# A change to a kernel

A Trainium2 kernel in Tile. Each change is traced through the code before it is run; then its result is given, and at the end why.

## The inputs

From the reference program:

~~~python
D_MODEL = 1024
BATCH = 1
SEQ = 512
DEPTH = 2
N_MIXERS = 2
N_HEADS = 16
HEAD_DIM = D_MODEL // N_HEADS
Q_BLOCK = 128
SSM_GROUP = 16
N_GROUPS = D_MODEL // SSM_GROUP
STATE = 64
D_FF = ((8 * D_MODEL // 3 + 127) // 128) * 128
CONV_W = 3
N_ATTN = (DEPTH + 1) // 2
N_SSM = DEPTH // 2
EPS = 1e-6
DT_MIN = 1e-3
DT_MAX = 1e-1
kernel_name = "hybrid_stickbreak_s5_convffn_adaln"
_drawn_inputs = setup_inputs
def setup_inputs(seed: int = 0) -> dict:
    key = jax.random.key(seed)
    ks = iter(jax.random.split(key, 40))
    nrm = lambda shape, std: jax.random.normal(next(ks), shape, jnp.float32) * std
    D, G, P, H, F = D_MODEL, N_GROUPS, STATE, SSM_GROUP, D_FF
    n_idx = jnp.arange(P, dtype=jnp.float32)
    inp = {}
    inp["x"] = nrm((BATCH, SEQ, D), 1.0)
    inp["c"] = nrm((BATCH, D), 1.0)
    inp["norm_mix"] = 1.0 + nrm((DEPTH, D), 0.02)
    inp["norm_ffn"] = 1.0 + nrm((DEPTH, D), 0.02)
    inp["w_mod"] = nrm((DEPTH, D, 6 * D), 0.5 * D ** -0.5)
    inp["b_mod"] = nrm((DEPTH, 6 * D), 0.02)
    inp["w_qkv"] = nrm((N_ATTN, D, 3 * D), D ** -0.5)
    inp["w_o_attn"] = nrm((N_ATTN, D, D), D ** -0.5)
    inp["w_in_ssm"] = nrm((N_SSM, D, D), D ** -0.5)
    inp["a_re"] = -0.5 + nrm((N_SSM, G, P), 0.01)
    inp["a_im"] = math.pi * n_idx + nrm((N_SSM, G, P), 0.01)
    inp["log_dt"] = jax.random.uniform(next(ks), (N_SSM, G), jnp.float32,
                                       math.log(DT_MIN), math.log(DT_MAX))
    inp["b_re"] = nrm((N_SSM, G, P, H), (2 * H) ** -0.5)
    inp["b_im"] = nrm((N_SSM, G, P, H), (2 * H) ** -0.5)
    inp["c_re"] = nrm((N_SSM, G, H, P), (2 * P) ** -0.5 * 4.0)
    inp["c_im"] = nrm((N_SSM, G, H, P), (2 * P) ** -0.5 * 4.0)
    inp["d_skip"] = nrm((N_SSM, D), 1.0)
    inp["w_glu"] = nrm((N_SSM, D, D), D ** -0.5)
    inp["b_glu"] = nrm((N_SSM, D), 0.02)
    inp["w_o_ssm"] = nrm((N_SSM, D, D), D ** -0.5)
    inp["w_up"] = nrm((DEPTH, D, 2 * F), D ** -0.5)
    inp["conv_w"] = nrm((DEPTH, CONV_W, 2 * F), CONV_W ** -0.5)
    inp["conv_b"] = nrm((DEPTH, 2 * F), 0.02)
    inp["w_down"] = nrm((DEPTH, F, D), F ** -0.5)
    inp["norm_out"] = 1.0 + nrm((D,), 0.02)
    inp["w_fin"] = nrm((D, 2 * D), 0.5 * D ** -0.5)
    inp["b_fin"] = nrm((2 * D,), 0.02)
    return inp
def setup_inputs(seed=0):
    import zlib
    import numpy as np
    out = dict(_drawn_inputs(seed))
    spreads = {}
    factors = {'norm_mix': 8.0,
     'norm_ffn': 7.087,
     'a_re': 64.0,
     'b_im': 2.688,
     'c_im': 2.677,
     'b_glu': 64.0,
     'conv_b': 7.45,
     'norm_out': 8.333,
     'b_re': 2.978,
     'c_re': 2.949,
     'b_fin': 2.902}
    for name, (base, spread) in spreads.items():
        noise = np.random.default_rng([zlib.crc32(name.encode()), seed]).standard_normal(out[name].shape)
        drawn = base * np.exp(spread * noise) if base else spread * noise
        out[name] = __import__('jax').numpy.asarray(drawn.astype(out[name].dtype))
    for name, factor in factors.items():
        out[name] = (out[name] * factor).astype(out[name].dtype)
    return out
~~~

## The kernel

This version passes the check below. Parts that the changes do not touch are left out, as marked.

~~~python
import math
from contextlib import ExitStack, contextmanager
import concourse.bass as bass
import concourse.tile as tile
from concourse import mybir
F32 = mybir.dt.float32
F32R = mybir.dt.float32r
BF16 = mybir.dt.bfloat16
I32 = mybir.dt.int32
AF = mybir.ActivationFunctionType
ALU = mybir.AluOpType
PSUM = bass.MemoryType.PSUM
DRAM = bass.MemoryType.DRAM
P = 128
T = 512
D = 1024
KD = D // P
F = 2816
NF = F // P
NH = 16
HD = 64
NG = 64
NPAIR = NG // 2
GROUPS = (8, 8, 6)
CH = 8
NC = T // CH
EPS = 1e-6
NW = 5
MIDK = 1
STATK = 0
HEADK = 6
HEADS = (1, 2)
HEADB = (3, 2)
# ... lines 34 to 40 stand in the diff
NHOLD = 2
APIN = 7
FILL = (7, 8, 13, 16)
FILL0 = (8, 10, 12, 14)
FILL7 = (6, 9, 12, 15)
TST = (0, 2, 3)
FINK = 5
FINV = 1
FINA = 8
FINS = 8
FINT = 1
FINL = 1
FORD = (0, 1, 2, 3, 4, 5, 6, 7)
FINC = 512
# ... lines 55 to 61 left out
QK = 'kq'
BGA = 3
# ... lines 64 to 66 left out
_COLS = [("c0", KD), ("norm_mix", 2 * KD), ("norm_ffn", 2 * KD), ("b_mod", 96), ("norm_out", KD),
         ("b_fin", 16), ("b_glu", KD), ("conv_w", 2 * 3 * 2 * NF), ("conv_b", 2 * 2 * NF),
         ("d_skip", KD), ("log_dt", NPAIR), ("a_re", NPAIR), ("a_im", NPAIR)]
_OFF = {}
# ... lines 71 to 74 left out
NSMALL = _n
NMOD = _OFF["conv_w"]
OUT_SHAPE = (2, D * T // 2)
def trunk(tc, I, out, tap=lambda *a: None):
    with ExitStack() as ctx:
        _trunk(ctx, tc, I, out, tap)
def _trunk(ctx, tc, I, out, tap):
    nc = tc.nc
    V, S, G, PE, SP = nc.vector, nc.scalar, nc.gpsimd, nc.tensor, nc.sync
    def pool(name, bufs=1, **kw):
        return ctx.enter_context(tc.tile_pool(name=name, bufs=bufs, **kw))
    cp = pool("const")
    wp = pool("wp")
    xp = pool("xp")
    hp_ = pool("hp")
    np_ = pool("np")
    mm = pool("mm", 6, space=PSUM)
    aux = pool("aux", 2, space=PSUM)
    dram = pool("dram", space=DRAM)
    def bank(p=None, name="ps"):
        p = p or mm
        return p.tile([P, 512], F32, tag="b", name=name)
    x = [xp.tile([P, T], F32, tag=f"x{k}", name=f"x{k}") for k in range(KD)]
    small = cp.tile([P, NSMALL], F32, tag="small", name="small")
    consts = cp.tile([P, 272], F32, tag="consts", name="consts")
# ... lines 100 to 116 stand in the diff
    def sm(name, i=0, n=KD):
        o = _OFF[name] + i
        return small[:, o:o + n]
    pin = {"head": []}
    line = {}
    def follow(eng, fn):
        with tc.issue_after(line[eng].ins) if eng in line else ExitStack():
            line[eng] = fn()
        return line[eng]
    def load_w(src, n=D, name="w", own=None, lined=False):
        raw = wp.tile([P, D], F32, tag="wraw", bufs=3, name=name + "_r")
        if isinstance(own, list):
            pin["load"] = SP.dma_start(raw, src)
            cols = slice(0, D // 2), slice(D // 2, D)
            for q, cs in enumerate(cols):
                pe_pin(S.activation(own[q], raw[:, cs], AF.Copy))
            for q, cs in enumerate(cols):
                pe_pin(V.tensor_tensor(own[2 + q], raw[:, cs], own[q].bitcast(F32), ALU.subtract))
            return own[:2], own[2:]
        if own:
            wh, wl = (own.tile([P, D], F32R, tag=name + g, name=name + g) for g in ("_h", "_l"))
        else:
            wh = wp.tile([P, D], F32R, tag="wH", bufs=NW, name=name + "_h")
            wl = wp.tile([P, D], F32R, tag="wL", bufs=NW, name=name + "_l")
        pin["load"] = SP.dma_start(raw[:, :n], src)
        order = follow if lined else lambda eng, fn: fn()
        order("S", lambda: S.activation(wh[:, :n], raw[:, :n], AF.Copy))
        pin["split"] = order("V", lambda: V.tensor_tensor(wl[:, :n], raw[:, :n], wh[:, :n].bitcast(F32), ALU.subtract))
        return wh, wl
    def mm3(ps, lhs, rhs, start, stop, pinned=False):
        (ah, al), (bh, bl) = lhs, rhs
        ins = PE.matmul(ps, ah, bh, start=start, stop=False)
        if pinned:
            tc.keep_in_program_order(ins)
        PE.matmul(ps, ah, bl, start=False, stop=False)
        PE.matmul(ps, al, bh, start=False, stop=stop)
    def head_w(srcs, nm):
        hx = ExitStack()
        own = hx.enter_context(tc.tile_pool(name=f"hw{nm}", bufs=1, side="right", reuse_waits="tile"))
        return hx, [load_w(src, name=f"{nm}{q}", own=own if q < 2 else None) for q, src in enumerate(srcs)]
    def wk(w, k):
        if isinstance(w[0], list):
            return tuple(half[k // 4][:, k % 4 * P:(k % 4 + 1) * P] for half in w)
        return w[0][:, k * P:(k + 1) * P], w[1][:, k * P:(k + 1) * P]
    raw = cp.tile([P, 112], F32, tag="modraw", name="modraw")
    mod = cp.tile([P, 112], F32, tag="mod", name="mod")
    G.memset(raw, 0.0)
    def gemv_step(col, pinned=True, w=None, load=True, lined=False, queue=SP):
        if w is None:
            w = gvp.tile([P, D], F32, tag="wg", bufs=2, name=f"wg{col}")
        if load:
            queue.dma_start(w, I["w_modT"][col * P:(col + 1) * P, :])
        mul = lambda: V.scalar_tensor_tensor(w, w, 1.0, cact, ALU.mult, ALU.mult, accum_out=raw[:, col:col + 1])
        ins = follow("V", mul) if lined else mul()
        if pinned and not lined:
            tc.keep_in_program_order(ins)
# ... lines 173 to 175 left out
    def mcol(l, v, j):
        return l * 48 + v * 8 + j
# ... lines 178 to 182 left out
    def bg(n, pinned=True, lined=False, queue=SP):
        while n > 0 and bgq:
            c, f = bgq.pop(0)
            if c is None:
                gemv_fin(f)
            else:
                gemv_step(c, pinned, lined=lined, queue=queue)
                n -= 1
        if bgq and bgq[0][0] is None:
            gemv_fin(bgq.pop(0)[1])
# ... lines 193 to 196 left out
    HALF = (slice(0, T // 2), slice(T // 2, T))
    FULL = slice(0, T)
    def new_acc():
        return np_.tile([P, T], F32, tag="acc", bufs=1, name="acc")
    def acc_sq(acc, k, cr=FULL):
        if k == 0:
            S.activation(acc[:, cr], x[0][:, cr], AF.Square)
        else:
            sq = np_.tile([P, T], F32, tag="sq", bufs=2, name="sq")
            S.activation(sq[:, cr], x[k][:, cr], AF.Square)
            V.tensor_tensor(acc[:, cr], acc[:, cr], sq[:, cr], ALU.add)
    def rstd_new(acc):
        return dict(acc=acc, ps=bank(aux, "stat"), dg=np_.tile([P, T], F32, tag="dg", bufs=1, name="dg"), bc={})
    def pe_pin(ins):
        tc.keep_in_program_order(ins)
    def sqrt_table():
        warm = np_.tile([P, 64], F32, tag="warm", bufs=1, name="warm")[:, 0:1]
        tc.keep_in_program_order(S.activation(warm, ones[:, 0:1], AF.Sqrt))
    def rstd_y(R, cr, pinned=False, more=(), between=lambda: None):
        t0, t1 = cr.start // P, cr.stop // P
        ps = R["ps"]
        parts = [R["acc"]] + list(more)
        for q, part in enumerate(parts):
            if q:
                between()
            for i in range(t0, t1):
                ins = PE.matmul(ps[:, i:i + 1], part[:, i * P:(i + 1) * P], ones[:, 0:1], start=q == 0 and (i == t0 or len(parts) == 1), stop=q == len(parts) - 1 and (i == t1 - 1 or q == 0))
                if pinned:
                    pe_pin(ins)
        v, sd, y, t = (np_.tile([P, 4], F32, tag=g, bufs=2, name=g)[:, :t1 - t0] for g in ("nv", "nsd", "ny", "ntm"))
        R["nsd"] = S.activation(sd, ps[:, t0:t1], AF.Sqrt, bias=epst, scale=1.0 / D)
        V.tensor_scalar(v, ps[:, t0:t1], 1.0 / D, EPS, ALU.mult, ALU.add)
        V.reciprocal(y, sd)
        V.tensor_tensor(t, y, y, ALU.mult)
        V.scalar_tensor_tensor(t, v, -0.5, t, ALU.mult, ALU.mult)
        V.scalar_tensor_tensor(y, t, 1.5, y, ALU.add, ALU.mult)
        return y
    def rstd_stat(R, cr, pinned=False):
        t0, t1 = cr.start // P, cr.stop // P
        dg = R["dg"]
# ... lines 237 to 240 left out
    def rstd_bc(R, cr, pl, pinned=False):
        bc = bank(pl, "rbc")
# ... lines 243 to 246 left out
    def new_h():
        hh = [hp_.tile([P, T], F32R, tag=f"hH{k}", name=f"hH{k}") for k in range(KD)]
        hl = [hp_.tile([P, T], F32R, tag=f"hL{k}", name=f"hL{k}") for k in range(KD)]
# ... lines 250 to 252 left out
    def norm_tile(h, k, bc, a, b, cr=FULL, pinned=False, first=None, mid=None):
        n = cr.stop - cr.start
        t = np_.tile([P, T], F32, tag="nt1", bufs=2, name="nt1")[:, :n]
        u = np_.tile([P, T], F32, tag="nt2", bufs=1, name="nt2")[:, :n]
        for part in HALF if cr == FULL and isinstance(bc, dict) else (cr,):
            src = bc[part.start] if isinstance(bc, dict) else bc
            pin["nt"] = V.tensor_tensor(t[:, part.start - cr.start:part.stop - cr.start], x[k][:, part], src[:, part], ALU.mult)
        hh, hl = h[0][k][:, cr], h[1][k][:, cr]
        hf = hh.bitcast(F32)
        keep = pe_pin if pinned else lambda ins: None
        keep(pin["nt"])
        if first:
            first()
        act = S.activation(hh, t, AF.Identity, bias=b[:, k:k + 1], scale=a[:, k:k + 1])
        keep(act)
        aff = S.activation(u, t, AF.Identity, bias=b[:, k:k + 1], scale=a[:, k:k + 1])
        keep(aff)
        if mid:
            mid()
        dve = V.tensor_tensor(hl, u, hf, ALU.subtract)
        keep(dve)
        pin["head"].append([act, aff, dve])
    def head_mm(R, h, a, b, hd):
        pin["head"] = []
        todo = [(k, HALF[0]) for k in range(HEADK)] + [(k, HALF[1]) for k in range(HEADK)] + [(k, FULL) for k in range(HEADK, KD)]
        made = 0
        for n, (k, cr) in enumerate(todo):
            while made < (min(n + 3, HEADK) if cr == HALF[0] else n + 1):
                norm_tile(h, todo[made][0], R["bc"], a, b, todo[made][1])
# ... lines 282 to 289 left out
    def behind_head(pins=None):
        with ExitStack() as st:
            for ins in pin["head"][-1] if pins is None else pins:
                st.enter_context(tc.issue_after(ins.ins))
            yield
    def resid(mt, ps, gate, cr, acc2, perm, lined=False):
# ... lines 296 to 299 left out
        add = lambda: V.scalar_tensor_tensor(xs, pv, gate, xs, ALU.mult, ALU.add)
# ... lines 301 to 303 left out
    def out_proj(wsrc, rhs, gcol, acc2, nm, tail=TAIL, perm=False, n=D, after=lambda: None, part=(), last=None, head=None, getw=None, step=lambda: None, early={}):
# ... lines 305 to 310 left out
        def run(ps, w, cr, mid={}, k0=0, pinned=False):
# ... lines 312 to 339 left out
        R = rstd_new(acc2)
        ca, cb = HALF
        for mt, w, ps in ws:
            run(ps, w, ca, pinned=True)
            resid(mt, ps, gate(mt), ca, acc2, perm)
        for q, (mt, w, ps) in enumerate(ws):
            mid = {}
# ... lines 347 to 360 left out
    def ffn(l, R, prep=None, last=None, hook=lambda: None):
# ... lines 362 to 365 left out
        with ExitStack() as fc:
            fp = fc.enter_context(tc.tile_pool(name=f"ffn{l}", bufs=1, reuse_waits="tile"))
            todo = []
# ... lines 369 to 374 left out
            def split_next(lined=True):
                if todo:
                    src, n, nm = todo.pop(0)
# ... lines 378 to 382 left out
            def conv(i, s, ps):
                mt = s * NF + i
                ca = fp.tile([P, T], F32, tag=f"ca{s}", bufs=2, name=f"ca{s}")
                cw = _OFF["conv_w"] + l * 3 * 2 * NF + mt
                cb = _OFF["conv_b"] + l * 2 * NF + mt
# ... lines 388 to 390 left out
                    follow("V", lambda: V.scalar_tensor_tensor(ca[:, q:], ps[:, :T - q], tapw[2 - q], ca[:, q:], ALU.mult, ALU.add))
# ... lines 392 to 399 left out
                follow("V", lambda: V.tensor_tensor(m, ga, cv, ALU.mult))
# ... lines 401 to 404 left out
                follow("V", lambda: V.tensor_tensor(gl, m, gh.bitcast(F32), ALU.subtract))
# ... lines 406 to 415 left out
            for gi, gn in enumerate(GROUPS):
# ... lines 417 to 420 left out
                if gi == 0:
# ... lines 422 to 425 left out
                    for q in range(4):
                        with behind_head(pin["head"][HEADW[q]]):
                            split_next(False)
                    pin["prep"] = [pin["split"]]
# ... lines 430 to 433 left out
                for i in range(i, i0 + gn):
                    av = []
                    for s in range(2):
                        w, ps = take(), bank(name=f"up{l}_{i}_{s}")
                        for k in range(KD):
                            mm3(ps, wk(w, k), (h[0][k], h[1][k]), k == 0, k == KD - 1)
                        av.append(ps)
                    gs.append(unit_out(i, i - i0, av, split_next))
                    if l or i - i0 < (8, 0, 3)[gi]:
                        bg(BGU if l else 1, lined=True)
                    pace(11.0)
                def after():
                    if l == 0 and gi < 2:
                        bg(1, lined=True)
                    pace(5.4)
                head = None
                if gi == 2 and prep:
                    while step():
                        pass
                    head = [I["w_in"][bi * P:(bi + 1) * P, :] for bi in range(4)], "win"
                R2 = out_proj(lambda mt: I["w_down"][(l * KD + mt) * P:(l * KD + mt + 1) * P, i0 * P:(i0 + gn) * P], gs, mcol(l, 5, 0),
                         acc2 if gi == 2 else None, f"dn{l}_{gi}_", tail=TAIL + (FINT if last else 0), n=gn * P, after=after, last=last if gi == 2 else None, head=head,
                         getw=lambda mt: take(), step=split_next)
                i0 += gn
            while step():
                pass
        return R2
    def attention(acc):
        with ExitStack() as av_, ExitStack() as ac:
# ... lines 463 to 607 stand in the diff
            ap = ac.enter_context(tc.tile_pool(name="attn", bufs=1, reuse_waits="tile"))
            kz = [[ap.tile([P, T], F32R, tag=f"kz{b}{h2}", name=f"kz{b}{h2}") for h2 in range(2)] for b in range(2)]
            for b in range(2):
                for h2 in range(2):
                    G.memset(kz[b][h2][(1 - h2) * HD:(2 - h2) * HD].bitcast(F32), 0.0)
            with behind_head([last_load]):
                SP.dma_start(sV[0:1, :].rearrange("o (a b) -> (o a) b", a=16), kz[0][0][HD:HD + 16, :D // 16].bitcast(F32))
            vs = [otile(i, f"vs{i}") for i in range(8)]
            for i in range(8):
                nb, tt = divmod(i, 4)
                SP.dma_start(sV[1 + tt * P:1 + (tt + 1) * P, nb * 512:(nb + 1) * 512], vn[:, tt, nb * 512:(nb + 1) * 512])
            for i in range(8):
                nb, tt = divmod(i, 4)
                SP.dma_start(vs[i], sV[tt * P:(tt + 1) * P, nb * 512:(nb + 1) * 512])
            def v_diff(i, order):
                nb, tt = divmod(i, 4)
                dst = vn[:, tt, nb * 512:(nb + 1) * 512]
                order("V", lambda: V.tensor_tensor(dst, dst, vs[i], ALU.subtract))
            scale = HD ** -0.5
            oT = [None] * 8
# ... lines 628 to 634 stand in the diff
            def proj(pr, todo=None):
                units, r = [], [None, None]
# ... lines 637 to 643 stand in the diff
                        else:
                            todo.append(lambda: evict(s, ps))
                def evict(s, ps):
                    lo, hi = slice(0, HD), slice(HD, P)
                    if s:
                        kl = kz[pr % 2]
                        st = [ap.tile([P, T], F32R, tag=g, bufs=2, name=f"{g}{pr}") for g in ("kA", "kB")]
                    else:
                        st = [np_.tile([P, T], F32, tag=g, bufs=2, name=f"q_{g}{pr}").bitcast(F32R) for g in ("sq", "nt1")]
                    heads = ((st[0], lo, hi), (st[1], hi, lo))
                    for t, own, other in heads:
                        order("S", lambda: S.activation(t[own], ps[own], AF.Copy))
                        if s:
                            order("S", lambda: S.activation(t[other], ps[own], AF.Copy))
                    for h2, (t, own, other) in enumerate(heads):
                        order("V", lambda: V.tensor_tensor(kl[h2][own] if s else t[other], ps[own], t[own].bitcast(F32), ALU.subtract))
                    r[s] = st + kl if s else st
                for nm in QK:
                    s, w, ps = "qk".index(nm), qkw[pr, nm], bank(name=f"{nm}{pr}")
                    units += [lambda s=s, w=w, ps=ps, k=k: unit(s, w, ps, k) for k in range(KD)]
                return units
            def z_row(pr, i, order=free):
                qs, ks = qk[pr]
                if i == 0:
                    wts[pr] = [[None] * 4 for _ in range(2)]
# ... lines 669 to 671 left out
                for h2 in range(2):
                    z = bank(mm if (i, h2) in ZM else aux, f"z{pr}_{i}_{h2}")
                    q = qs[h2][:, i * P:(i + 1) * P]
                    pe_pin(PE.matmul(z[:, :m], q, ks[h2][:, :m], start=True, stop=False))
                    pe_pin(PE.matmul(z[:, :m], q, ks[2 + h2][:, :m], start=False, stop=True))
                    zs.append(z)
                for h2 in range(2):
                    om = ap.tile([P, T], F32, tag="om", bufs=OMB, name="om")
                    order("S", lambda: S.activation(om[:, :n], zs[h2][:, :n], AF.Sigmoid, scale=-scale))
# ... lines 681 to 713 left out
            def window(pr, units, fill=FILL, hooks={}):
                n, done = len(units), 0
                pv = pr - 1
                for st, share in enumerate(fill):
# ... lines 718 to 730 left out
                    if pr < 8 and st < 4:
                        z_row(pr, st)
                    if st in hooks:
                        hooks[st]()
                for u in units[done:]:
                    u()
            def wsrc(mt):
                return I["w_oa"][mt * P:(mt + 1) * P, :]
            def middle(pr, gemvs, split, own=lambda k: None):
                todo, pv = [], pr - 1
                units = proj(pr + 1, todo)
                work = lambda q: bg(gemvs[q], lined=True, queue=G)
                def run(a, b):
                    for u in units[a:b]:
# ... lines 745 to 755 left out
                todo[0]()
                split[1]()
                run(8, 13)
                own(0)
                av(pv, (0, 1), follow)
                t_grp(pv, 2, follow)
                z_row(pr, 2, follow)
                own(1)
                run(13, 16)
                todo[1]()
                av(pv, (2, 3), follow)
                z_row(pr, 3, follow)
# ... lines 768 to 779 stand in the diff
                        evict()
                    for i in range(2, 8):
                        v_diff(i, follow)
            part = []
            window(0, proj(1), FILL0)
            with behind_head([last_load]):
                bg(BGA, queue=G)
            for nm in QK:
                qk_load(2, nm)
            for pr in range(1, 6):
                middle(pr, (2, 1, 1) if pr > 1 else (0, 1, 1), [lambda nm=nm: qk_load(pr + 2, nm, True) for nm in QK])
            oh, ol = [None] * KD, [None] * KD
            def o_tiles(k):
                oh[k], ol[k] = (hp_.tile([P, T], F32R, tag=f"h{g}{k}", name=f"o{g}{k}") for g in "HL")
            def o_split(k, order=follow):
                o_tiles(k)
                order("S", lambda: S.activation(oh[k], oT[k], AF.Copy))
                order("V", lambda: V.tensor_tensor(ol[k], oT[k], oh[k].bitcast(F32), ALU.subtract))
            def out_w(mt):
                part.append([load_w(wsrc(mt), name=f"wo{mt}", lined=True), None])
# ... lines 800 to 805 left out
            def wo_unit(mt, k):
                if not k:
                    part[mt][1] = bank(name=f"wo{mt}")
                if oh[k] is None:
                    o_split(k)
                mm3(part[mt][1], wk(part[mt][0], k), (oh[k], ol[k]), k == 0, False, APIN < 8)
# ... lines 812 to 814 left out
            with behind_head([pin["scan"]]):
                bg(4, False)
            early = {mt: load_w(wsrc(mt), name=f"wo{mt}", lined=True) for mt in (3, 4)}
            def half_w(mt, tags):
                early[mt] = load_w(wsrc(mt), name=f"wo{mt}", own=[otile(q, f"wo{mt}_{i}").bitcast(F32R) for i, q in enumerate(tags)])
# ... lines 820 to 822 left out
            R = out_proj(wsrc, list(zip(oh, ol)), mcol(0, 2, 0), acc2, "wo", part=[(w, ps, 7) for w, ps in part], early=early,
                         head=([up_src(0, q, s) for q in range(2) for s in range(2)], "upo"))
# ... lines 825 to 831 left out
    def ssm_prep(fc):
        pp = fc.enter_context(tc.tile_pool(name="prep", bufs=1, reuse_waits="tile"))
        E = G
        def cmul(orr, oi, ar, ai, br, bi, t1, t2, e=E):
# ... lines 836 to 843 left out
        def gen():
# ... lines 845 to 848 left out
            pt_ = tc1.enter_context(tc.tile_pool(name="prept", bufs=1, reuse_waits="tile"))
            def v32(tag, n=NPAIR, dt=F32):
                return pt_.tile([P, n], dt, tag=tag, name=tag)
            def expo(dst, src):
# ... lines 853 to 860 left out
                cs = [1 / 5040, 1 / 720, 1 / 120, 1 / 24, 1 / 6, 0.5, 1.0]
# ... lines 862 to 932 left out
            HP = NPAIR // 2
            for hb in range(2):
                ps_ = slice(hb * HP, (hb + 1) * HP)
                tb = pt_.tile([P, 2, HP, NC], F32, tag="tb", name="tb")
                tt = pt_.tile([P, 2, HP, 32], F32, tag="tt", name="tt")
# ... lines 938 to 952 left out
            pb = tc2.enter_context(tc.tile_pool(name="prepb", bufs=1, reuse_waits="tile"))
            kza = pb.tile([P, 2, 112 + P], F32, tag="kz", name="kz")
# ... lines 955 to 1008 left out
                bc = pb.tile([P, 2, 4, 16], F32, tag="bc", name="bc")
# ... lines 1010 to 1054 left out
    sV = dram.tile([T + 1, D], F32, tag="sV", name="sV")
    def ssm(R):
# ... lines 1057 to 1059 left out
        with ExitStack() as zc:
# ... lines 1061 to 1063 left out
            with ExitStack() as sc:
# ... lines 1065 to 1068 left out
                    d["R"] = tp.tile([P, 2, 256], F32, tag="pR", bufs=2, name="pR")
# ... lines 1070 to 1073 left out
                    d["T"] = tp.tile([P, 8, P], F32, tag="pT", bufs=2, name="pT")
# ... lines 1075 to 1090 left out
                def mm(*q, **kw):
# ... lines 1092 to 1108 left out
                def st_scan(bi):
# ... lines 1110 to 1119 left out
                    R = d["R"]
# ... lines 1121 to 1136 left out
                    st = d["st"] = sts[bi % 2]
# ... lines 1138 to 1141 left out
                def st_out(bi):
                    d = blk[bi]
                    u, st = d["u"], d["st"]
# ... lines 1145 to 1190 left out
                for s_ in range(2, 10):
# ... lines 1192 to 1205 left out
                    if s_ >= 8:
                        with behind_head([pin["comb"]]):
                            bg(4, False)
                    run(100)
                gw, g5 = glu_w(NGLU), bank(aux, name=f"glu{NGLU}")
                for k in range(KD - 1):
                    mm3(g5, wk(gw, k), (zh[0][k], zh[1][k]), k == 0, False, True)
                glu_units(KD - 1)
                run(100)
                mm3(g5, wk(gw, KD - 1), (zh[0][KD - 1], zh[1][KD - 1]), False, True, True)
# ... lines 1216 to 1218 left out
            for mt in range(KD):
                if mt < len(gb):
                    ps = gb[mt]
                else:
                    w = glu_w(mt)
                    ps = bank(name=f"glu{mt}")
                    for k in range(KD):
                        mm3(ps, wk(w, k), (zh[0][k], zh[1][k]), k == 0, k == KD - 1)
                sg = gp.tile([P, T], F32, tag="sg", bufs=2, name="sgl")
                S.activation(sg, ps, AF.Sigmoid, bias=sm("b_glu", mt, 1))
                V.tensor_tensor(sg, sg, zf[mt], ALU.mult)
                gh = gp.tile([P, T], F32R, tag=f"gzH{mt}", name=f"gzH{mt}")
                gl = gp.tile([P, T], F32R, tag=f"gzL{mt}", name=f"gzL{mt}")
                S.activation(gh, sg, AF.Copy)
                V.tensor_tensor(gl, sg, gh.bitcast(F32), ALU.subtract)
                gz.append((gh, gl))
                if mt >= len(gb):
                    bg(2)
            acc2 = new_acc()
            R = out_proj(lambda mt: I["w_os"][mt * P:(mt + 1) * P, :], gz, mcol(1, 2, 0), acc2, "wos", perm=True, after=lambda: bg(min(1, sum(q[0] is not None for q in bgq) - 24)),
                         head=([up_src(1, q, s) for q in range(2) for s in range(2)], "uph"))
        return R
# ... lines 1241 to 1266 stand in the diff
    R = ffn(0, R, prep=ssm_prep)
    for k in range(KD):
        tap(f"x2_{k}", x[k])
    R = ssm(R)
    for k in range(KD):
        tap(f"x3_{k}", x[k])
    b = mod[:, mcol(2, 0, 0):mcol(2, 0, 0) + KD]
    H = T // 2
    out_t = out[0].rearrange("(d t) -> d t", t=H)
    out_n = out[1].rearrange("(t d) -> t d", d=D)
    with ExitStack() as fctx:
        F_ = {}
        def hook():
            bg(1000)
            gctx.close()
            op = F_["op"] = fctx.enter_context(tc.tile_pool(name="fin", bufs=1, side="right", reuse_waits="tile"))
            F_["a"] = scale_of("norm_out", 0, mcol(2, 1, 0))
            sF = dram.tile([D], F32, tag="sF", name="sF")
            SP.dma_start(sF.rearrange("(k p) -> p k", p=P), b)
            F_["brow"] = op.tile([P, D], F32, tag="brow", name="brow")
            SP.dma_start(F_["brow"], sF.rearrange("(o d) -> o d", o=1).to_broadcast([P, D]))
        ca, cb = HALF
        def last(R):
            op, a, brow = F_["op"], F_["a"], F_["brow"]
            bcs = op.tile([P, H], F32, tag="bcs", name="bcs")
            bci = S.activation(bcs, R["bc"][0][:, ca], AF.Copy)
            sq = op.tile([P, T], F32, tag="sq", name="sq7")
            sqi = V.tensor_tensor(sq[:, cb], x[KD - 1][:, cb], x[KD - 1][:, cb], ALU.mult)
            xa = [op.tile([P, H], F32, tag=f"xa{k}", name=f"xa{k}") for k in range(KD)]
            for k in range(KD - 1):
                G.tensor_scalar(xa[k], x[k][:, cb], a[:, k:k + 1], 0.0, ALU.mult, ALU.add)
            S.activation(xa[KD - 1], x[KD - 1][:, cb], AF.Copy, scale=a[:, KD - 1:KD])
            pt = [bank(name=f"fin{q}") for q in range(4)]
            def tr(ks):
                for k in ks:
                    for tt in range(2):
# ... lines 1303 to 1310 left out
                        V.tensor_tensor(t, x[k][:, ca], R["bc"][0][:, ca], ALU.mult)
# ... lines 1312 to 1320 left out
            for q in [(1, n - 1)] + [(tt, c) for tt in range(2) for c in range(n) if (tt, c) != (1, n - 1)]:
                tt, c = q
                cs = slice(c * FINC, (c + 1) * FINC)
                src = pt[2 * tt + c * FINC // 512][:, c * FINC % 512:c * FINC % 512 + FINC]
                o = op.tile([P, FINC], F32, tag="on", bufs=2 * n, name="fn")
# ... lines 1326 to 1331 left out
        ffn(1, R, last=last, hook=hook)
def _layout(i):
# ... lines 1334 to 1346 left out
    small = {
# ... lines 1348 to 1407 left out
~~~

## The check

Each version is built for the chip and then run in the instruction-level simulator with its race detector on. The run must end, and the outputs must be finite and agree with the reference within bounds. A version can fail by a data race, a semaphore race, a deadlock, NaN or inf, wrong values, a read of memory that it has not written, or a refusal by the build. The simulator fills memory that was never written with NaN and refuses most reads of bytes that still belong to an earlier tile. Tile gives a tile its slot at its first write; tiles of one tag take their slots in the order in which the code first writes them, while other ready work may be reordered; a deadlock over slots is found when the kernel is built.

## Change 1, to the kernel above

~~~diff
--- before.py
+++ after.py
@@ -34,7 +34,9 @@
 HEADW = (4, 8, 11, 13)
 UPRE = 12
 NACC = 6
-NIDLE = (5, 2, 2, 8, 4)
+NIDLE = (5, 5, 4)
+KLATE = 5
+VDVE = (2, 5, 7)
 USTG = (6, 7)
 BGU = 2
 PACE = 6.0
@@ -100,17 +102,13 @@
     gctx = ExitStack()
     gvp = gctx.enter_context(tc.tile_pool(name="gemv", bufs=1, side="right"))
     cact = gvp.tile([P, D], F32, tag="cact", name="cact")
-    crow = wp.tile([P, D], F32, tag="wraw", bufs=3, name="crow")[0:1, :]
-    SP.dma_start(crow, I["c"])
-    crows = wp.tile([P, D], F32, tag="wraw", bufs=3, name="crows")
-    for k in range(KD):
-        SP.dma_start(x[k], I["xT"][k * P:(k + 1) * P, :])
+    crow = wp.tile([P, D], F32, tag="wraw", bufs=3, name="crow")
+    SP.dma_start(crow, I["c"].to_broadcast([P, D]))
     ident = consts[:, 0:128]
     maskf = consts[:, 128:256]
     delta = consts[:, 256:272]
     ones = cp.tile([P, P], F32, tag="ones", name="ones")
     V.memset(ones, 1.0)
-    V.memset(crows, 0.0)
     epst = cp.tile([P, 1], F32, tag="epst", name="epst")
     V.memset(epst, EPS)
     maskb = cp.tile([P, T], BF16, tag="maskb", name="maskb")
@@ -463,145 +461,226 @@
             vp = av_.enter_context(tc.tile_pool(name="attnv", bufs=1, reuse_waits="tile"))
             otile = lambda i, nm: vp.tile([P, T], F32, tag=f"o{i}", name=nm)
             wgs = vp.tile([P, 4, D], F32, tag="vn", name="wgs")
+            use = [(1, k) for k in range(KLATE)] + [(0, k) for k in range(KLATE)] + [(v, k) for k in range(KLATE, KD) for v in (1, 0)]
+            slot = {q: wgs[:, n % 4, :] for n, q in enumerate(use)}
             def wload(v, k):
                 c = mcol(0, v, k)
-                pe_pin(SP.dma_start(wgs[:, (2 * k + 1 - v) % 4, :], I["w_modT"][c * P:(c + 1) * P, :]))
+                pin["load"] = SP.dma_start(slot[v, k], I["w_modT"][c * P:(c + 1) * P, :])
+                pe_pin(pin["load"])
+            raws = {}
+            def vload(k):
+                raws[k] = wp.tile([P, D], F32, tag="wraw", bufs=3, name=f"wv{k}_r")
+                pin["load"] = SP.dma_start(raws[k], I["w_v"][k * P:(k + 1) * P, :])
+                pe_pin(pin["load"])
+            def xload(k, queue=SP):
+                pe_pin(queue.dma_start(x[k], I["xT"][k * P:(k + 1) * P, :]))
+            xload(0, G)
+            G.dma_start(small[:, :NMOD], I["small"][:, :NMOD])
+            xload(1, G)
             wload(1, 0)
-            SP.dma_start(consts, I["consts"])
-            SP.dma_start(small[:, :NMOD], I["small"][:, :NMOD])
-            wload(0, 0)
-            a = cp.tile([P, KD], F32, tag="Amix0", name="Amix0")
-            def loads(k):
-                for v in (1, 0):
-                    wload(v, k)
-                raw = wp.tile([P, D], F32, tag="wraw", bufs=3, name=f"wv{k}_r")
-                pin["load"] = SP.dma_start(raw, I["w_v"][k * P:(k + 1) * P, :])
-                pe_pin(pin["load"])
-                return raw
-            def high(k):
-                w = [wp.tile([P, D], F32R, tag=f"w{g.upper()}", bufs=NW, name=f"wv{k}_{g}") for g in "hl"]
-                pe_pin(S.activation(w[0], raws[k], AF.Copy))
-                return w
-            def gv_mul(v, k):
-                gemv_step(mcol(0, v, k), True, wgs[:, (2 * k + 1 - v) % 4, :], False)
+            vload(0)
+            wload(1, 1)
+            xload(2)
+            vload(1)
+            xload(3)
+            wload(1, 2)
+            xload(4)
+            vload(2)
+            xload(5)
+            wload(1, 3)
+            xload(6)
+            vload(3)
+            xload(7)
+            pe_pin(SP.dma_start(consts, I["consts"]))
+            wload(1, 4)
+            vload(4)
+            pe_pin(SP.dma_start(small[:, NMOD:], I["small"][:, NMOD:]))
+            for k in range(3):
+                wload(0, k)
+            vload(5)
+            wload(0, 3)
+            wload(0, 4)
+            wload(1, 5)
+            vload(6)
+            wload(0, 5)
+            wload(1, 6)
+            vload(7)
+            for q in use[-3:]:
+                wload(*q)
+            last_load = pin["load"]
+            a, ab, ar, c0 = (cp.tile([P, KD], F32, tag=g, name=g) for g in ("Amix0", "ab", "ar", "c0t"))
+            b = mod[:, 0:KD]
+            pe_pin(V.scalar_tensor_tensor(ab, sm("b_mod", mcol(0, 1, 0)), 1.0, sm("norm_mix", 0), ALU.add, ALU.mult))
             def gv(v, k):
-                gv_mul(v, k)
-                gv_act(v, k)
-            def gv_act(v, k):
-                c = mcol(0, v, k)
-                pe_pin(S.activation(mod[:, c:c + 1], raw[:, c:c + 1], AF.Identity, bias=sm("b_mod", c, 1)))
-                if v:
-                    gain(k)
+                gemv_step(mcol(0, v, k), True, slot[v, k], False)
             def gain(k):
-                wn = sm("norm_mix", k, 1)
-                pe_pin(S.activation(a[:, k:k + 1], mod[:, mcol(0, 1, k):mcol(0, 1, k) + 1], AF.Identity, bias=wn, scale=wn))
-            def prods(k, w):
-                for i in vo:
-                    nb, tt = divmod(i, 4)
-                    mm3(vb[i], (h[0][k][:, tt * P:(tt + 1) * P], h[1][k][:, tt * P:(tt + 1) * P]),
-                        (w[0][:, nb * 512:(nb + 1) * 512], w[1][:, nb * 512:(nb + 1) * 512]), k == 0, k == KD - 1, k == 0)
-            R = rstd_new(acc)
-            R["bc"] = {0: bank(aux, "rbc"), T // 2: bank(name="rbc")}
-            rb = np_.tile([P, T], F32, tag="sq", bufs=2, name="rb")
-            raw0 = wp.tile([P, D], F32, tag="wraw", bufs=3, name="wv0_r")
-            pe_pin(SP.dma_start(raw0, I["w_v"][0:P, :]))
-            raws = {1: loads(1)}
-            SP.dma_start(small[:, NMOD:], I["small"][:, NMOD:])
-            wv0 = [wp.tile([P, D], F32R, tag=f"w{g.upper()}", bufs=NW, name=f"wv0_{g}") for g in "hl"]
-            idle = pin["idle"]
-            gv_mul(1, 0)
-            idle(NIDLE[2])
-            y = rstd_y(R, FULL, True)
-            gv_act(1, 0)
-            idle(NIDLE[3])
-            def dg(cr):
-                for i in range(cr.start // P, cr.stop // P):
-                    dst = R["dg"][:, i * P:(i + 1) * P]
-                    if cr.start:
-                        G.tensor_scalar(dst, ident, y[:, i:i + 1], 0.0, ALU.mult, ALU.add)
-                    else:
-                        pe_pin(S.activation(dst, ident, AF.Copy, scale=y[:, i:i + 1]))
-            def rbc(cr):
-                pe_pin(PE.matmul(R["bc"][cr.start][:, cr], ones, R["dg"][:, cr], start=True, stop=True))
-            def high0(q):
-                cs = slice(q * 512, (q + 1) * 512)
-                pe_pin(S.activation(wv0[0][:, cs], raw0[:, cs], AF.Copy))
-            def low0(q):
-                cs = slice(q * 512, (q + 1) * 512)
-                pe_pin(V.tensor_tensor(wv0[1][:, cs], raw0[:, cs], wv0[0][:, cs].bitcast(F32), ALU.subtract))
+                c = mcol(0, 1, k)
+                pe_pin(S.activation(a[:, k:k + 1], raw[:, c:c + 1], AF.Identity, bias=ab[:, k:k + 1], scale=sm("norm_mix", k, 1)))
+            def shift(k):
+                pe_pin(S.activation(b[:, k:k + 1], raw[:, k:k + 1], AF.Identity, bias=sm("b_mod", k, 1)))
             h = new_h()
-            nt = np_.tile([P, T], F32, tag="nt1", bufs=2, name="nt1_0")
-            af = np_.tile([P, T], F32, tag="nt2", bufs=1, name="nt2_0")
-            def norm0(cr):
-                pe_pin(V.tensor_tensor(nt[:, cr], x[0][:, cr], R["bc"][cr.start][:, cr], ALU.mult))
-            def affine0(cr):
-                for dst in (h[0][0], af):
-                    pe_pin(S.activation(dst[:, cr], nt[:, cr], AF.Identity, bias=mod[:, 0:1], scale=a[:, 0:1]))
-            def rest0(cr):
-                pe_pin(V.tensor_tensor(h[1][0][:, cr], af[:, cr], h[0][0][:, cr].bitcast(F32), ALU.subtract))
-            ca, cb = HALF
-            vo = (0, 1, 4, 5, 2, 3, 6, 7)
+            wv = {}
+            def high(k, q=None):
+                cs = slice(0, D) if q is None else slice(q * 512, (q + 1) * 512)
+                if not q:
+                    wv[k] = [wp.tile([P, D], F32R, tag=f"w{g.upper()}", bufs=NW, name=f"wv{k}_{g}") for g in "hl"]
+                pe_pin(S.activation(wv[k][0][:, cs], raws[k][:, cs], AF.Copy))
+            def low(k, q=None):
+                cs = slice(0, D) if q is None else slice(q * 512, (q + 1) * 512)
+                pe_pin(V.tensor_tensor(wv[k][1][:, cs], raws[k][:, cs], wv[k][0][:, cs].bitcast(F32), ALU.subtract))
+            def xa_high(k):
+                pe_pin(S.activation(h[0][k], x[k], AF.Copy, scale=a[:, k:k + 1]))
+            def xa_low(k):
+                pe_pin(V.scalar_tensor_tensor(h[1][k], x[k], a[:, k:k + 1], h[0][k].bitcast(F32), ALU.mult, ALU.subtract))
+            def first_high(k):
+                shift(k)
+                if k >= KLATE:
+                    pe_pin(S.activation(ar[:, k:k + 1], a[:, k:k + 1], AF.Copy, scale=rb[:, 0:1]))
+                for dst in (h[0][k][:, 0:1], c0[:, k:k + 1]):
+                    pe_pin(S.activation(dst, x[k][:, 0:1], AF.Identity, bias=b[:, k:k + 1], scale=ar[:, k:k + 1]))
+            def first_low(k):
+                pe_pin(V.tensor_tensor(h[1][k][:, 0:1], c0[:, k:k + 1], h[0][k][:, 0:1].bitcast(F32), ALU.subtract))
+            sqs = {0: acc}
+            def square(k):
+                if k:
+                    sqs[k] = np_.tile([P, T], F32, tag=("sq", "nt1")[k % 2], bufs=2, name="sq")
+                pe_pin(S.activation(sqs[k], x[k], AF.Square))
+            def add(k):
+                pe_pin(V.tensor_tensor(acc, acc, sqs[k], ALU.add))
+            va, vz = (1, 2, 3, 5, 6, 7), (0, 4)
             vb = [None] * 8
-            for n, i in enumerate(vo):
-                vb[i] = bank(mm if n < 6 else aux, f"v{i}")
-            def prod0(tiles, terms):
+            TERMS = (0, 0), (0, 1), (1, 0)
+            def prods(k, tiles, terms=TERMS):
                 for i in tiles:
                     nb, tt = divmod(i, 4)
                     for p_, q in terms:
-                        pe_pin(PE.matmul(vb[i], h[p_][0][:, tt * P:(tt + 1) * P], wv0[q][:, nb * 512:(nb + 1) * 512], start=p_ == 0 and q == 0, stop=False))
-            HI, LO = ((0, 0), (0, 1)), ((1, 0),)
-            dg(ca)
-            dg(cb)
-            rbc(ca)
+                        pe_pin(PE.matmul(vb[i], h[p_][k][:, tt * P:(tt + 1) * P], wv[k][q][:, nb * 512:(nb + 1) * 512],
+                                         start=k == 0 and (p_, q) == (0, 0), stop=k == KD - 1 and (p_, q) == (1, 0)))
+            idle = pin["idle"]
+            idle(NIDLE[1], x[0])
+            idle(NIDLE[2], cact)
+            for i in va:
+                vb[i] = bank(name=f"v{i}")
+            high(0, 0)
+            gv(1, 0)
+            gain(0)
+            xa_high(0)
+            low(0, 0)
+            high(0, 1)
+            low(0, 1)
+            xa_low(0)
+            square(0)
+            square(1)
+            for q in TERMS:
+                for half in (va[:3], va[3:]):
+                    prods(0, half, (q,))
+            for k in range(1, 4):
+                high(k)
+                gv(1, k)
+                gain(k)
+                xa_high(k)
+                for q in (2 * k - 2, 2 * k - 1):
+                    if q:
+                        add(q)
+                low(k)
+                xa_low(k)
+                for q in (2 * k, 2 * k + 1):
+                    square(q)
+                if k < 3:
+                    prods(k, va)
+            prods(3, va[:4])
+            for q in (6, 7):
+                add(q)
+            sqrt_table()
+            R = rstd_new(acc)
+            st = R["ps"]
+            for i in range(4):
+                pe_pin(PE.matmul(st[:, i:i + 1], acc[:, i * P:(i + 1) * P], ones[:, 0:1], start=i == 0, stop=i == 3))
+            prods(3, va[4:])
+            high(4)
+            gv(1, 4)
+            nv, nsd, y, ntm = (np_.tile([P, 4], F32, tag=g, bufs=2, name=g) for g in ("nv", "nsd", "ny", "ntm"))
+            pe_pin(S.activation(nsd, st[:, :4], AF.Sqrt, bias=epst, scale=1.0 / D))
+            gain(4)
+            xa_high(4)
+            pe_pin(V.tensor_scalar(nv, st[:, :4], 1.0 / D, EPS, ALU.mult, ALU.add))
+            pe_pin(V.reciprocal(y, nsd))
+            pe_pin(V.tensor_tensor(ntm, y, y, ALU.mult))
+            pe_pin(V.scalar_tensor_tensor(ntm, nv, -0.5, ntm, ALU.mult, ALU.mult))
+            pe_pin(V.scalar_tensor_tensor(y, ntm, 1.5, y, ALU.add, ALU.mult))
+            low(4)
+            xa_low(4)
+            for i in range(4):
+                dst = R["dg"][:, i * P:(i + 1) * P]
+                if i < 2:
+                    pe_pin(S.activation(dst, ident, AF.Copy, scale=y[:, i:i + 1]))
+                else:
+                    G.tensor_scalar(dst, ident, y[:, i:i + 1], 0.0, ALU.mult, ALU.add)
+            yv = np_.tile([P, 4], F32, tag="yv", bufs=1, name="yv")
+            G.tensor_copy(yv, y)
+            G.memset(yv[0:1, 0:1], 1.0)
+            prods(4, va[:4])
+            rbp = bank(aux, "rbc")
+            for cr in HALF:
+                pe_pin(PE.matmul(rbp[:, cr], ones, R["dg"][:, cr], start=True, stop=True))
+            rb = np_.tile([P, T], F32, tag="sq", bufs=2, name="rb")
+            pe_pin(S.activation(rb, rbp, AF.Copy))
+            prods(4, va[4:])
             gv(0, 0)
-            high0(0)
-            raws[2] = loads(2)
-            rbc(cb)
-            idle(NIDLE[4])
-            norm0(ca)
-            norm0(cb)
-            pe_pin(S.activation(h[0][0][:, ca], nt[:, ca], AF.Identity, bias=mod[:, 0:1], scale=a[:, 0:1]))
-            low0(0)
-            high0(1)
-            pe_pin(S.activation(af[:, ca], nt[:, ca], AF.Identity, bias=mod[:, 0:1], scale=a[:, 0:1]))
-            low0(1)
-            rest0(ca)
-            affine0(cb)
-            prod0(vo[:2], HI[:1])
-            prod0(vo[:2], HI[1:])
-            prod0(vo[2:4], HI)
-            prod0(vo[:4], LO)
-            for cr in HALF:
-                pe_pin(S.activation(rb[:, cr], R["bc"][cr.start][:, cr], AF.Copy))
-            gv(1, 1)
-            rest0(cb)
-            prod0(vo[4:], HI)
-            prod0(vo[4:], LO)
-            w = high(1)
-            for k in range(1, KD):
-                def mid():
-                    nxt[0] = high(k + 1) if k < KD - 1 else None
-                    pe_pin(V.tensor_tensor(w[1], raws[k], w[0].bitcast(F32), ALU.subtract))
-                    if k < KD - 1:
-                        gv(1, k + 1)
-                nxt = [None]
+            pe_pin(V.tensor_scalar(ar[:, :KLATE], a[:, :KLATE], rb[:, 0:1], None, ALU.mult))
+            for i in vz:
+                vb[i] = bank(aux, f"v{i}")
+            for k in range(KLATE):
+                first_high(k)
+                if k < KLATE - 1:
+                    gv(0, k + 1)
+                first_low(k)
+                prods(k, vz)
+            def norm(k):
+                norm_tile(h, k, rb, a, b, FULL, True)
+            for k in range(KLATE, KD):
+                high(k)
+                gv(1, k)
+                gain(k)
+                xa_high(k)
+                low(k)
+                xa_low(k)
                 gv(0, k)
-                norm_tile(h, k, rb, a, mod[:, 0:KD], FULL, True, None, mid)
-                if k + 2 < KD:
-                    raws[k + 2] = loads(k + 2)
-                prods(k, w)
-                w = nxt[0]
-            last_load = pin["load"]
+                first_high(k)
+                first_low(k)
+                prods(k, va + vz)
+                if k == KD - 2:
+                    norm(0)
             G.memset(maskb[:, :T - P], 0.0)
             G.tensor_scalar(maskb[:, T - P:], maskf, -1.0, 1.0, ALU.mult, ALU.add)
             vn = vp.tile([P, 4, D], F32, tag="vn", name="vn")
-            for i in range(8):
+            def v_evict(i):
                 nb, tt = divmod(i, 4)
                 dst = vn[:, tt, nb * 512:(nb + 1) * 512]
-                if i % 2:
-                    V.tensor_copy(dst, vb[i])
+                if i in VDVE:
+                    pe_pin(V.tensor_scalar(dst, vb[i], yv[:, tt:tt + 1], None, ALU.mult))
                 else:
-                    S.activation(dst, vb[i], AF.Copy)
+                    pe_pin(S.activation(dst, vb[i], AF.Copy, scale=yv[:, tt:tt + 1]))
+            qkw = {}
+            for nm in QK:
+                s = "qk".index(nm)
+                qkr = wp.tile([P, D], F32, tag="wraw", bufs=3, name=f"w{nm}0_r")
+                pe_pin(SP.dma_start(qkr, I["w_qk"][s * P:(s + 1) * P, :]))
+                qkw[0, nm] = [wp.tile([P, D], F32R, tag=f"w{g.upper()}", bufs=NW, name=f"w{nm}0_{g}") for g in "hl"], qkr
+            def qk_split(nm):
+                (wh, wl), qkr = qkw[0, nm]
+                pe_pin(S.activation(wh, qkr, AF.Copy))
+                pe_pin(V.tensor_tensor(wl, qkr, wh.bitcast(F32), ALU.subtract))
+                qkw[0, nm] = wh, wl
+            norm(1)
+            ev = list(va + vz)
+            for q, k in enumerate(range(2, KD)):
+                v_evict(ev.pop(0))
+                if q < 2:
+                    qk_split(QK[q])
+                norm(k)
+            for i in ev:
+                v_evict(i)
             tap("vn", vn)
             warm = np_.tile([P, 64], F32, tag="warm", bufs=1, name="warm")[:, 0:1]
             pe_pin(S.activation(warm, ones[:, 0:1], AF.Sigmoid))
@@ -628,7 +707,6 @@
             qk = [None] * 8
             wts = [None] * 8
             free = lambda eng, fn: fn()
-            qkw = {}
             def qk_load(pr, nm, lined=False):
                 s = "qk".index(nm)
                 qkw[pr, nm] = load_w(I["w_qk"][(2 * pr + s) * P:(2 * pr + s + 1) * P, :], name=f"w{nm}{pr}", lined=lined)
@@ -637,7 +715,7 @@
                 qk[pr] = r
                 order = free if todo is None else follow
                 def unit(s, w, ps, k):
-                    mm3(ps, wk(w, k), (h[0][k], h[1][k]), k == 0, k == KD - 1, pr > 0)
+                    mm3(ps, wk(w, k), (h[0][k], h[1][k]), k == 0, k == KD - 1, True)
                     if k == KD - 1:
                         if todo is None:
                             evict(s, ps)
@@ -768,12 +846,15 @@
                 for k in range(2, KPRE):
                     own(k)
             for pr in range(2):
-                for nm in QK:
-                    qk_load(pr, nm)
-                if pr == 0:
+                if pr:
+                    for nm in QK:
+                        qk_load(pr, nm)
+                else:
                     todo = []
-                    for u in proj(0, todo):
-                        u()
+                    units = proj(0, todo)
+                    for k in range(KD):
+                        units[k]()
+                        units[KD + k]()
                     for i in range(2):
                         v_diff(i, free)
                     for evict in todo:
@@ -1241,26 +1322,13 @@
     acc = new_acc()
     warm0 = np_.tile([P, 64], F32, tag="warm", bufs=1, name="warm")[:, 0:1]
     pe_pin(S.activation(warm0, ones[:, 0:1], AF.Silu))
-    pe_pin(S.activation(crows[0:1, :], crow, AF.Silu))
-    sqrt_table()
+    pe_pin(S.activation(cact, crow, AF.Silu))
     spare = bank(name="spare")
     def idle(n, rhs=None):
         for q in range(n):
             pe_pin(PE.matmul(spare[:, :P], ones, ones if rhs is None else rhs[:, :P], start=True, stop=True))
     pin["idle"] = idle
     idle(NIDLE[0])
-    pc = [bank(name=f"pc{q}") for q in range(2)]
-    for q in range(2):
-        pe_pin(PE.matmul(pc[q], ones, crows[:, q * 512:(q + 1) * 512], start=True, stop=True))
-    for k in range(KD):
-        idle(NIDLE[1], x[k])
-    for k in range(KD):
-        sq = acc if k == 0 else np_.tile([P, T], F32, tag=("sq", "nt1")[k % 2], bufs=2, name="sq")
-        S.activation(sq, x[k], AF.Square)
-        if k in (0, 2):
-            pe_pin(V.tensor_copy(cact[:, k * 256:k * 256 + 512], pc[k // 2]))
-        if k:
-            pe_pin(V.tensor_tensor(acc, acc, sq, ALU.add))
     R = attention(acc)
     for k in range(KD):
         tap(f"x1_{k}", x[k])
~~~

### Trace

1. The hunks in order, without judgement.
- Constants: `NIDLE` becomes three entries; `KLATE = 5` and `VDVE` are new.
- Setup: `crow` becomes a `[P, D]` broadcast load (tag `wraw`, bufs 3). `crows` and the early x loads go.
- Attention head: the 16 `w_modT` loads go through `use`/`slot` into the four rows of `wgs`. `vload` fills `wraw` tiles, `xload` fills x. All these loads stand before any compute. V is formed from x*a, scaled by rstd at eviction through `yv`, with column 0 of h replaced. Banks `va` come from `mm`, `vz` from `aux`. Q/K weights of pair 0 load early.
- `qkw = {}` moves up; `unit` pins always; pair 0's units interleave.
- Tail: `cact` comes straight from Silu of `crow`; the squares and sums move into attention.

2. Constants and setup. `NIDLE[0..2]` are the only indices the diff leaves in use. `crow` is written in full by its broadcast DMA before `S.activation(cact, crow, AF.Silu)` reads it, and both operands are SBUF on 128 partitions. `ones` is still memset. This closes.

3. PSUM slots. `mm` has 6 slots. `spare` holds one, and `va` asks for six. The last printed use of `spare` in this stretch is `idle(NIDLE[2], cact)`, before the first `va` bank, so the sixth `va` bank waits only for earlier matmuls. `aux` has 2 slots: `stat` is read by `nsd` and `nv`, and `rbc` by `rb`, all before `vz` is written. The product chains start with `k == 0 and (p_, q) == (0, 0)`, one full bank each, so no chain clears another's bits. This closes.

4. The `wgs` rows. `use` is (1,0)..(1,4), (0,0)..(0,4), (1,5),(0,5),(1,6),(0,6),(1,7),(0,7), with n = 0..15. Row n % 4:
- row 0: (1,0) n=0, (1,4) n=4, (0,3) n=8, (1,6) n=12;
- row 1: (1,1), (0,0), (0,4), (0,6);
- row 2: (1,2), (0,1), (1,5), (1,7);
- row 3: (1,3), (0,2), (0,5), (0,7).

`wgs` is one tile, `wgs = vp.tile([P, 4, D], ...)`. Its rows are slices, not slots of a rotating tag. Dependencies on it therefore follow the order in which the code writes the accesses.

5. Question: does each gv stand between its load and the next load of the same row? All loads come first: `wload(1, 0)` … `wload(1, 4)` … `wload(1, 6)`, then `for q in use[-3:]: wload(*q)`. Only after `last_load`, after the definitions and after `for i in va` comes `gv(1, 0)`. Row 0 has by then been written four times in program order. So n=4 is only a write after n=0's write, and no dependency on the row makes it wait for `gv(1, 0)`. `gv(1, 0)` reads row 0 after the write of n=12, that is `wload(1, 6)`. The removed code kept the pattern: `loads(2)` stood after `gv_mul(1, 0)` and `gv(0, 0)`, the readers of the rows it refills.

6. What that gives if it runs: `gemv_step` computes `scalar_tensor_tensor(w, w, 1.0, cact, ...)` in place with `accum_out=raw[:, col:col+1]`. Column mcol(0,1,0) would hold the dot product for (1,6). `gv(1, 4)` would then read the same row already multiplied by `cact`. The values would be finite but wrong in almost every scale and shift column. Whether the run gets there depends on the waits.

7. The waits on SP. `wload` and `vload` both end in `pe_pin`, so they keep program order: … `vload(0)`, `vload(1)`, `vload(2)`, `vload(3)`, … `wload(1, 4)`, `vload(4)`, … `wload(1, 6)`. Tag `wraw` has 3 slots:
- `crow` takes the first, `wv0_r` the second, `wv1_r` the third.
- `wv2_r` takes `crow`'s slot after Silu, which needs only `crow`. This is satisfied.
- `wv3_r` needs the next slot, that of `wv0_r`, free; `wv1_r` is no earlier to be freed.

`wv0_r` is freed after `high(0, 0)`, `low(0, 0)`, `high(0, 1)` and `low(0, 1)`.

8. When can those readers run? On ScalarE the pinned order is `high(0, 0)`, `gain(0)`, `xa_high(0)`, `high(0, 1)`. `gain(0)` reads `raw[:, c:c + 1]`, written by `gv(1, 0)`. On VectorE `low(0, 0)` is pinned behind `gv(1, 0)` as well, since `low` puts its own instruction through `pe_pin`. So the release of `wv0_r` needs `gv(1, 0)`. By step 5 `gv(1, 0)` needs `wload(1, 6)` complete. On SP `wload(1, 6)` is pinned behind `vload(3)`, which needs the release of `wv0_r`.

The chain closes: `vload(3)` → `low(0, 1)` → `gv(1, 0)` → `wload(1, 6)` → `vload(3)`.

9. Can another order escape? Another free `wraw` slot would be needed, but `wv1_r` is read by `high(1)` and `low(1)`, which follow `gain(0)` and `gv(1, 0)` on the same engines, and `crow`'s slot goes to `wv2_r`. If row tracking covered the whole tile, the read would wait on still later loads, which are also behind `vload(3)`. The gpsimd queue carries only x[0], x[1] and part of `small`, so it does not help. No pinned member of the cycle may move.

10. The remaining places, briefly. `sq`/`nt1` squares: even k use `sq`, odd use `nt1`, two slots each, and `add` reads each before reuse; `rb` follows `add(6)`. `qkr` loads rotate behind `wv7_r`. `G.tensor_copy(yv, y)` precedes `G.memset(yv[0:1, 0:1], 1.0)` with a tracked overlap, and both are SBUF. `tensor_scalar(dst, vb[i], yv..., None, ALU.mult)` has one PSUM tensor input, which the Trainium skill's PSUM page allows for VectorE.

11. The algebra of V. With c = b·Wv, only token 0 receives c, through `first_high`; tokens from 1 on are rstd·(x·a)·Wv. `v_diff` subtracts `vs`, which is `vn` shifted by one row, from `vn`. Row 0 becomes v0 with c, as wanted. Row 1 becomes u1 − (u0 + c), whereas the true difference is u1 − u0. No printed line restores c there. This would be a second source of wrong values, met only if the run went on.

12. Weighing. Steps 5 and 11 would give wrong values, but step 8 stops the kernel first and on every schedule. The slot of `wv3_r` cannot be freed until `gv(1, 0)`, whose last writer is a load pinned behind it on SP. It is a cycle over a slot, which is found while the kernel is built. The forecast is a deadlock, with wrong values as the alternative should the builder order those loads otherwise.

Verdict before the run: it deadlocks (chance of passing: 4 in 100).

### Result

The version deadlocked.

~~~text
DeadlockException: Deadlock detected!
Tile wg18_870 (needed by I-871, InstDMACopy from kernel.py::166) is waiting for a slot of tag 'wg' of pool 'gemv' (bufs=2); all of that tag's slots are held by wg16_864, wg17_867.
Tile wv3_r_142 (needed by I-143, InstDMACopy from kernel.py::473) is waiting for a slot of tag 'wraw' of pool 'wp' (bufs=3); all of that tag's slots are held by wv0_r_128, wv1_r_132, wv2_r_137.
If the tiles on a line above must be live at the same time, raise bufs= for their tag or give some of them another tag.
  line 1472, in kernel: with tile.TileContext(nc, schedule_with_timeline_sim=True) as tc:
~~~

## Trying a fix

Step 8 found this: `wv3_r`, the fourth `vload`, waits for `wraw`, held by `wv0_r`, `wv1_r` and `wv2_r`, because `gv(1, 0)` follows every refill of its row. The `wg18` line likely follows from it. Step 11's missing c in difference row 1 also needs mending.

~~~diff
--- before.py
+++ after.py
@@ -490,28 +490,15 @@
             wload(1, 3)
             xload(6)
-            vload(3)
             xload(7)
             pe_pin(SP.dma_start(consts, I["consts"]))
-            wload(1, 4)
-            vload(4)
             pe_pin(SP.dma_start(small[:, NMOD:], I["small"][:, NMOD:]))
-            for k in range(3):
-                wload(0, k)
-            vload(5)
-            wload(0, 3)
-            wload(0, 4)
-            wload(1, 5)
-            vload(6)
-            wload(0, 5)
-            wload(1, 6)
-            vload(7)
-            for q in use[-3:]:
-                wload(*q)
-            last_load = pin["load"]
-            a, ab, ar, c0 = (cp.tile([P, KD], F32, tag=g, name=g) for g in ("Amix0", "ab", "ar", "c0t"))
+            a, ab = (cp.tile([P, KD], F32, tag=g, name=g) for g in ("Amix0", "ab"))
             b = mod[:, 0:KD]
             pe_pin(V.scalar_tensor_tensor(ab, sm("b_mod", mcol(0, 1, 0)), 1.0, sm("norm_mix", 0), ALU.add, ALU.mult))
             def gv(v, k):
                 gemv_step(mcol(0, v, k), True, slot[v, k], False)
+                n = use.index((v, k)) + 4
+                if n < len(use):
+                    wload(*use[n])
             def gain(k):
                 c = mcol(0, 1, k)
@@ -529,16 +516,16 @@
                 cs = slice(0, D) if q is None else slice(q * 512, (q + 1) * 512)
                 pe_pin(V.tensor_tensor(wv[k][1][:, cs], raws[k][:, cs], wv[k][0][:, cs].bitcast(F32), ALU.subtract))
+                if q != 0 and k + 3 < KD:
+                    vload(k + 3)
             def xa_high(k):
                 pe_pin(S.activation(h[0][k], x[k], AF.Copy, scale=a[:, k:k + 1]))
             def xa_low(k):
                 pe_pin(V.scalar_tensor_tensor(h[1][k], x[k], a[:, k:k + 1], h[0][k].bitcast(F32), ALU.mult, ALU.subtract))
-            def first_high(k):
-                shift(k)
-                if k >= KLATE:
-                    pe_pin(S.activation(ar[:, k:k + 1], a[:, k:k + 1], AF.Copy, scale=rb[:, 0:1]))
-                for dst in (h[0][k][:, 0:1], c0[:, k:k + 1]):
-                    pe_pin(S.activation(dst, x[k][:, 0:1], AF.Identity, bias=b[:, k:k + 1], scale=ar[:, k:k + 1]))
-            def first_low(k):
-                pe_pin(V.tensor_tensor(h[1][k][:, 0:1], c0[:, k:k + 1], h[0][k][:, 0:1].bitcast(F32), ALU.subtract))
+            def shift_row(banks, ks):
+                for k in ks:
+                    for s in range(2):
+                        for q in range(2):
+                            pe_pin(PE.matmul(banks[s][0:1, :], b[:, k:k + 1], wv[k][q][:, s * 512:(s + 1) * 512].bitcast(F32),
+                                             start=k == ks[0] and q == 0, stop=k == ks[-1] and q == 1))
             sqs = {0: acc}
             def square(k):
@@ -619,5 +606,4 @@
             yv = np_.tile([P, 4], F32, tag="yv", bufs=1, name="yv")
             G.tensor_copy(yv, y)
-            G.memset(yv[0:1, 0:1], 1.0)
             prods(4, va[:4])
             rbp = bank(aux, "rbc")
@@ -627,13 +613,15 @@
             pe_pin(S.activation(rb, rbp, AF.Copy))
             prods(4, va[4:])
-            gv(0, 0)
-            pe_pin(V.tensor_scalar(ar[:, :KLATE], a[:, :KLATE], rb[:, 0:1], None, ALU.mult))
+            for k in range(KLATE):
+                gv(0, k)
+                shift(k)
+            cps = [bank(aux, f"c{s}") for s in range(2)]
+            shift_row(cps, range(KLATE))
+            ctile = [acc, R["dg"]]
+            for s in range(2):
+                pe_pin(S.activation(ctile[s][0:1, :], cps[s][0:1, :], AF.Copy))
             for i in vz:
                 vb[i] = bank(aux, f"v{i}")
             for k in range(KLATE):
-                first_high(k)
-                if k < KLATE - 1:
-                    gv(0, k + 1)
-                first_low(k)
                 prods(k, vz)
             def norm(k):
@@ -647,9 +635,9 @@
                 xa_low(k)
                 gv(0, k)
-                first_high(k)
-                first_low(k)
+                shift(k)
                 prods(k, va + vz)
                 if k == KD - 2:
                     norm(0)
+            last_load = pin["load"]
             G.memset(maskb[:, :T - P], 0.0)
             G.tensor_scalar(maskb[:, T - P:], maskf, -1.0, 1.0, ALU.mult, ALU.add)
@@ -682,4 +670,8 @@
             for i in ev:
                 v_evict(i)
+            cps = [bank(name=f"cl{s}") for s in range(2)]
+            shift_row(cps, range(KLATE, KD))
+            for s in range(2):
+                pe_pin(V.tensor_tensor(ctile[s][0:1, :], ctile[s][0:1, :], cps[s][0:1, :], ALU.add))
             tap("vn", vn)
             warm = np_.tile([P, 64], F32, tag="warm", bufs=1, name="warm")[:, 0:1]
@@ -703,4 +695,6 @@
                 dst = vn[:, tt, nb * 512:(nb + 1) * 512]
                 order("V", lambda: V.tensor_tensor(dst, dst, vs[i], ALU.subtract))
+                if tt == 0:
+                    order("V", lambda: V.tensor_tensor(dst[0:1, :], dst[0:1, :], ctile[nb][0:1, :], ALU.add))
             scale = HD ** -0.5
             oT = [None] * 8
~~~

Each refill of a `wgs` row now follows the `gv` that reads it, and each `vload` follows the last reader of its slot, so the cycle is gone. V stays free of c until its differences exist; c then joins row 0 alone. New risks are the borrowed `acc` and `dg` tiles, two more banks in each pool's rotation, `wv5` to `wv7` held longer, and left-out lines that might read these. A pass is somewhat likelier than not. Chance of passing: 64 in 100.

The patched version passed the check.

The run confirms that the build now orders every load and that the values agree; it does not test the shift-row hunks alone, and the patched version was not run on a chip. The patch cures the fault. It gives up the deferred first column, and the `vz` products of k below `KLATE` now wait for the shift row. The safety of borrowing `acc` and `dg` rests partly on left-out lines. The printed lines show no other place to mend.

## Why change 1 failed

The rule that decides the case, read from the code and borne out by the run: a pinned load that waits for a slot must not precede, in its queue, a load pinned behind it that the slot's last readers need. For slices of one tile, a read takes what the last write before it in program order left.

The kernel before the change kept both: `loads(2)` stood after the two gvs whose rows it refills.

On a chip. The build stops while the instructions are being ordered, so no program exists and nothing reaches a chip.

The trace in hindsight. The forecast was right. Steps 5, 7 and 8 decided it.

Step 6 says "almost every scale and shift column". Recounted, it is all 16: each row's first gv would read its fourth load, and the other three would read a row already multiplied. Not run.

Step 9 says "carries only x[0], x[1] and part of `small`". The code also puts `wg` loads on that queue through `bg(BGA, queue=G)`; the trace missed the message's `wg` line.

Step 11 was not run: the patched version drops `first_high` and `first_low` and adds c to row 0 after the subtraction, so its pass does not show what the old form would have given.

Step 10 says "even k use `sq`". That leaves out k = 0, whose square goes straight into `acc` (`sqs = {0: acc}`); nothing in the verdict rests on it.

To carry over. When pinned loads are hoisted above their consumers, count the loads of each rotating tag against `bufs`, and check whether the readers that free a slot need a load queued behind the one waiting. Refills of slices of one tile must stay after that slice's reader in program order.
